# A change to a kernel

A Trainium2 kernel in raw Bass for eight cores. Each change is traced through the code before it is run; then its result is given, and at the end why.

## The inputs

From the reference program:

~~~python
D_MODEL = 1024
BATCH = 1
SEQ = 512
DEPTH = 1
N_ATTN_HEADS = 8
HEAD_DIM = 64
ATTN_WIDTH = N_ATTN_HEADS * HEAD_DIM
MOBA_BLOCK = 256
MOBA_TOPK = 3
MOBA_Q_BLOCK = 64
N_SGU_GROUPS = 8
SGU_GROUP_DIM = 64
SGU_WIDTH = N_SGU_GROUPS * SGU_GROUP_DIM
SGU_CHUNK = 128
D_FF = 2816
CONV_WIDTH = 3
N_MOD = 6
EPS = 1e-6
IN_WIDTH = 3 * ATTN_WIDTH + 2 * SGU_WIDTH + 2 * D_MODEL
kernel_name = 'hybrid_moba_gmlp_convffn_adaln'
_drawn_inputs = setup_inputs
def setup_inputs(seed: int = 0) -> dict:
    key = jax.random.key(seed)
    ks = jax.random.split(key, 18)
    def nrm(k, shape, scale):
        return jax.random.normal(k, shape, jnp.float32) * scale
    L = DEPTH
    return {
        'x': nrm(ks[0], (BATCH, SEQ, D_MODEL), 1.0),
        'c': nrm(ks[1], (BATCH, D_MODEL), 1.0),
        'w_mod': nrm(ks[2], (L, D_MODEL, N_MOD * D_MODEL), 0.5 * D_MODEL ** -0.5),
        'b_mod': nrm(ks[3], (L, N_MOD * D_MODEL), 0.02),
        'g_mix': 1.0 + nrm(ks[4], (L, D_MODEL), 0.05),
        'w_in': nrm(ks[5], (L, D_MODEL, IN_WIDTH), D_MODEL ** -0.5),
        'g_sgu': 1.0 + nrm(ks[6], (L, SGU_WIDTH), 0.05),
        'w_sgu_s': nrm(ks[7], (L, N_SGU_GROUPS, SGU_CHUNK, SGU_CHUNK), SGU_CHUNK ** -0.5),
        'b_sgu_s': 1.0 + nrm(ks[8], (L, N_SGU_GROUPS, SGU_CHUNK), 0.1),
        'w_attn_br': nrm(ks[9], (L, ATTN_WIDTH, D_MODEL), ATTN_WIDTH ** -0.5),
        'w_sgu_br': nrm(ks[10], (L, SGU_WIDTH, D_MODEL), SGU_WIDTH ** -0.5),
        'w_out': nrm(ks[11], (L, D_MODEL, D_MODEL), D_MODEL ** -0.5),
        'g_ffn': 1.0 + nrm(ks[12], (L, D_MODEL), 0.05),
        'w_up': nrm(ks[13], (L, D_MODEL, 2 * D_FF), D_MODEL ** -0.5),
        'w_conv': nrm(ks[14], (L, CONV_WIDTH, 2 * D_FF), CONV_WIDTH ** -0.5),
        'b_conv': nrm(ks[15], (L, 2 * D_FF), 0.02),
        'w_down': nrm(ks[16], (L, D_FF, D_MODEL), D_FF ** -0.5),
        'g_final': 1.0 + nrm(ks[17], (D_MODEL,), 0.05),
    }
def setup_inputs(seed=0):
    import zlib
    import numpy as np
    out = dict(_drawn_inputs(seed))
    spreads = {}
    factors = {'b_mod': 2.904,
     'g_mix': 6.102,
     'g_sgu': 8.0,
     'b_sgu_s': 5.113,
     'g_ffn': 4.069,
     'b_conv': 8.0}
    for name, (base, spread) in spreads.items():
        noise = np.random.default_rng([zlib.crc32(name.encode()), seed]).standard_normal(out[name].shape)
        drawn = base * np.exp(spread * noise) if base else spread * noise
        out[name] = jnp.asarray(drawn.astype(out[name].dtype))
    for name, factor in factors.items():
        out[name] = (out[name] * factor).astype(out[name].dtype)
    return out
~~~

## The kernel

This version passes the check below. Parts that the changes do not touch are left out, as marked.

~~~python
from contextlib import ExitStack
import concourse.bass as bass
from concourse import mybir
P = 128
CORES = 8
D_MODEL, SEQ, HEADS, HEAD_DIM = 1024, 512, 8, 64
WIDTH = HEADS * HEAD_DIM
GROUPS, CHUNK = 8, 128
D_FF = 2816
EPS = 1e-6
KC = D_MODEL // P
WC = WIDTH // P
FC = D_FF // P
TT = SEQ // P
OWN = SEQ // CORES
HALO = 2
ROWS = OWN + HALO
WINDOW = CHUNK + OWN
FIRST = WINDOW - ROWS
LATER = WINDOW - P
N = 512
MASKED = -3.0e38
TILE = 2 * N
BLOCKS = TILE // P
T_KV = 0
T_Q = T_KV + KC
T_VS = T_Q + WC
T_U = T_VS + KC // 2
T_GATES = T_U + WC
T_BRANCH = T_GATES + 2 * KC
T_OUT = T_BRANCH + 2 * KC // 2
T_UP = T_OUT + KC
UP_GROUPS = FC // 2
BEHIND = 2
UP_AT = [T_UP + 4 * g + 2 * max(0, g - BEHIND) for g in range(UP_GROUPS)]
DOWN_AT = [UP_AT[g + BEHIND] + 4 if g + BEHIND < UP_GROUPS else UP_AT[-1] + 6 + 2 * (g + BEHIND - UP_GROUPS)
           for g in range(UP_GROUPS)]
TILES = T_UP + 3 * FC
PAIR = 2
SLOTS = 16
UNDER_WAY = 5
SHIFT_M, SCALE_M, GATE_M, SHIFT_F, SCALE_F, GATE_F = (KC * n for n in range(6))
MODS = [at + k for k in range(KC) for at in (SCALE_M, SHIFT_M)]
MODS += [at + k for at in (GATE_M, SCALE_F, SHIFT_F, GATE_F) for k in range(KC)]
STREAM = []
late = iter(range(2 * KC, 6 * KC))
def more(*what, mods=0):
    STREAM.extend([*what, *(("mod", next(late)) for _ in range(mods))])
# ... lines 49 to 61 left out
PLACE = {what: n for n, what in enumerate(STREAM)}
UP_BANKS = (0, 1, 6, 7)
OUT_BANKS = (2, 3, 7)
DOWN_BANK, OWN_BANK, GATE_BANK, GAIN_BANK = 2, 3, 4, 5
LAST = 2
LAST_BANKS = (GATE_BANK, GAIN_BANK, 0)
PARTS = [slice(0, N // 2), slice(N // 2, 3 * N // 4), slice(3 * N // 4, N)]
HALVES = [slice(n * N // 2, (n + 1) * N // 2) for n in range(2)]
C_BMOD = 0
C_GMIX = C_BMOD + 6 * KC
C_GFFN = C_GMIX + KC
C_WCONV = C_GFFN + KC
C_BCONV = C_WCONV + 3 * 2 * FC
C_GSGU = C_BCONV + 2 * FC
C_GFINAL = C_GSGU + WC
C_KEEP = C_GFINAL + KC
C_ROW = C_KEEP + 1
N_COLS = C_ROW + 1
F32 = mybir.dt.float32
ALU = mybir.AluOpType
ACT = mybir.ActivationFunctionType
def decoder_slice(nc, xT, cols_in, c_in, stream, w_near, w_far, few_in, out):
    with ExitStack() as ctx:
        def sem(name):
            return ctx.enter_context(nc.semaphore(name))
        def sb(name, shape):
            return ctx.enter_context(nc.sbuf_tensor(name, shape, F32))
# ... lines 89 to 92 left out
        vs = sb("vs", [P, 2, WIDTH])
        vs_squares = sb("vs_squares", [P, 2, WIDTH])
        spatial = sb("spatial", [P, 2, GROUPS + 1, ROWS])
# ... lines 96 to 107 left out
        small = sb("small", [P, 24])
# ... lines 109 to 123 left out
        pair = sb("pair", [P, P])
        bank = [ctx.enter_context(nc.psum_tensor(f"bank{n}", [P, N], F32)) for n in range(8)]
        def square(k):
            return (kT, v)[k // WC][:, k % WC]
        def turned(b):
            return bank[b][:, :WC * ROWS].rearrange("p (c r) -> p c r", r=ROWS)
        def out_bank(c):
            return bank[OUT_BANKS[c % 3]][:, :ROWS]
        diagonal = kT.rearrange("p c (n q) -> p (c n) q", q=P)
        own_tok, gate_tok, gain_tok, final = (v[:, n] for n in range(4))
# ... lines 134 to 136 left out
        x_landed = [sem(f"x_landed{n}") for n in range(4)]
        sgu_landed = sem("sgu_landed")
        few_landed = sem("few_landed")
        few_spread = sem("few_spread")
# ... lines 141 to 150 left out
        c_spread = sem("c_spread")
        c_ready = sem("c_ready")
        own_saved = sem("own_saved")
        squared = sem("squared")
        summed_four = sem("summed_four")
        squares_summed = sem("squares_summed")
        root_ready = sem("root_ready")
        normed = sem("normed")
        mod_ready = sem("mod_ready")
        h_ready = sem("h_ready")
        kv_done = sem("kv_done")
        k_ready = sem("k_ready")
        v_ready = sem("v_ready")
        qT_ready = sem("qT_ready")
        vs_ready = sem("vs_ready")
        vs_mean_ready = sem("vs_mean_ready")
        vs_root_ready = sem("vs_root_ready")
        vs_normed = sem("vs_normed")
        spatial_masked = sem("spatial_masked")
        u_ready = sem("u_ready")
        spatial_done = sem("spatial_done")
        gated = sem("gated")
        scores_done = sem("scores_done")
        scores_masked = sem("scores_masked")
        exp_done = sem("exp_done")
        probs_ready = sem("probs_ready")
        probs_turned = sem("probs_turned")
        probsT_ready = sem("probsT_ready")
        heads_done = sem("heads_done")
        attn_ready = sem("attn_ready")
        gate_ready = sem("gate_ready")
# ... lines 182 to 193 left out
        down_in = sem("down_in")
        pair_built = sem("pair_built")
        diagonal_ready = sem("diagonal_ready")
        spread_done = sem("spread_done")
# ... lines 198 to 202 left out
        def wait_landed(engine, what):
            entry = PLACE[what] // PAIR
            engine.wait_ge(landed[entry % SLOTS], 16 * (entry // SLOTS + 1))
        def wait_tiles(engine, t):
            engine.wait_ge(tile_done, t)
        def lies_at(what):
            place = PLACE[what]
            return ring[:, place // PAIR % SLOTS, place % PAIR * TILE:(place % PAIR + 1) * TILE]
        def tile_at(t):
            return lies_at(("tile", t))
        block = ctx.enter_context(nc.Block())
        @block.sync
        def _(sp):
            def load_x(n):
                chunks = slice(n * KC // 4, (n + 1) * KC // 4)
                sp.dma_start(h[:, chunks], xT[n]).then_inc(x_landed[n], 16)
            def load(entry):
                if entry >= SLOTS:
                    for of, m in STREAM[(entry - SLOTS) * PAIR:(entry - SLOTS + 1) * PAIR]:
                        sp.wait_ge(mod_used if of == "mod" else tile_done, m + 1)
                if entry >= UNDER_WAY:
                    sp.wait_ge(landed[(entry - UNDER_WAY) % SLOTS], 16 * ((entry - UNDER_WAY) // SLOTS + 1))
                slot = entry % SLOTS
                if entry < len(STREAM) // PAIR - 1:
                    sp.dma_start(ring[:, slot], stream[:, entry]).then_inc(landed[slot], 16)
                else:
                    for n, part in enumerate((slice(0, TILE), *(slice(TILE + 2 * p.start, TILE + 2 * p.stop) for p in PARTS))):
                        sp.dma_start(ring[:, slot, part], stream[:, entry, part]).then_inc(last_landed[n], 16)
            sp.dma_start(c_act[:1], c_in).then_inc(c_landed, 16)
            for n in range(4):
                load_x(n)
            sp.dma_start(cols[:], cols_in).then_inc(cols_landed, 16)
            for entry in range(len(STREAM) // PAIR):
                if entry == PLACE["tile", T_Q] // PAIR:
                    sp.dma_start(spatial[:, 0], w_near).then_inc(sgu_landed, 16)
                    sp.dma_start(spatial[:LATER, 1], w_far).then_inc(sgu_landed, 16)
                    sp.dma_start(few[:], few_in).then_inc(few_landed, 16)
                load(entry)
            for n in range(2):
                sp.wait_ge(out_ready[n], 1)
                sp.dma_start(out[:, HALVES[n]], final[:, HALVES[n]]).then_inc(out_landed, 16)
            sp.wait_ge(out_landed, 32)
        @block.gpsimd
        def _(pool):
            pool.memset(eps[:], EPS).then_inc(consts_built, 1)
            pool.memset(ones[:], 1.0).then_inc(consts_built, 1)
            pool.wait_ge(consts_built, 2)
            pool.affine_select(out=ident[:], in_=ones[:], compare_op=ALU.is_equal, fill=0.0, base=0,
                               pattern=[[-1, P]], channel_multiplier=1).then_inc(consts_built, 1)
            for n in range(4):
                pool.wait_ge(x_landed[n], 16)
            pool.tensor_copy(own[:], h[:, :, FIRST:WINDOW]).then_inc(own_saved, 1)
            pool.wait_ge(consts_built, 3)
            for n, source in enumerate((ident, pair)):
                if n:
                    pool.wait_ge(pair_built, n)
                pool.affine_select(out=pair[:], in_=source[:], compare_op=ALU.not_equal, fill=1.0, base=OWN * (1 - 2 * n),
                                   pattern=[[-1, P]], channel_multiplier=1).then_inc(pair_built, 1)
            halves_at = dict(pattern=[[1, P]], fill=0.0, compare_op=ALU.is_ge)
            pool.affine_select(out=half_of[:], in_=ones[:2], base=0, channel_multiplier=-(P // 2), **halves_at).then_inc(half_built, 1)
# ... lines 263 to 266 left out
            pool.wait_ge(cols_landed, 16)
            for of, (source, at) in enumerate(((cols, C_GFINAL), (mod, GATE_F))):
                pool.wait_ge(mod_ready, KC + 2 + of)
                for c in range(KC):
                    pool.tensor_scalar(diagonal[:, of * KC + c], ident[:], source[:, at + c:at + c + 1], None, ALU.mult) \
                        .then_inc(diagonal_ready, 1)
        @block.scalar
        def _(act):
            for k in range(0, KC, 2):
                act.wait_ge(x_landed[k // 2], 16)
                act.activation(square(k), h[:, k], ACT.Square).then_inc(squared, 1)
                if k >= WC:
                    n = (k - WC) // 2
                    act.wait_ge(c_spread, n + 1)
                    act.activation(c_act[:, n * N:(n + 1) * N], bank[1 + n][:], ACT.Silu).then_inc(c_ready, 1)
            act.wait_ge(squares_summed, 1)
            act.wait_ge(consts_built, 1)
            act.activation(rstd[:], bank[0][:], ACT.Sqrt, scale=1.0 / D_MODEL, bias=eps[:]).then_inc(root_ready, 1)
            for k in range(KC):
                act.wait_ge(normed, k + 1)
                act.wait_ge(mod_ready, k + 1)
                act.activation(h[:, k], h[:, k], ACT.Identity, scale=gain[:, 0, k:k + 1],
                               bias=mod[:, SHIFT_M + k:SHIFT_M + k + 1]).then_inc(h_ready, 1)
            for c in range(WC):
                act.wait_ge(kv_done, c + 1)
                act.copy(kT[:, c], bank[c][:]).then_inc(k_ready, 1)
            act.wait_ge(few_spread, 2)
            act.copy(bias[:], turned(1)).then_inc(bias_saved, 1)
            wait_tiles(act, T_VS)
            act.activation(qT[:], turned(2), ACT.Copy, scale=HEAD_DIM ** -0.5).then_inc(qT_ready, 1)
            wait_tiles(act, T_U)
            act.activation(vs[:, 0], bank[4][:], ACT.Gelu_apprx_tanh).then_inc(vs_ready, 1)
            act.activation(vs[:LATER, 1], bank[5][:LATER], ACT.Gelu_apprx_tanh).then_inc(vs_ready, 1)
            wait_tiles(act, T_GATES)
            act.activation(u[:], turned(6), ACT.Gelu_apprx_tanh).then_inc(u_ready, 1)
            act.wait_ge(vs_mean_ready, 1)
            act.activation(small[:, 4:6], small[:, 2:4], ACT.Sqrt).then_inc(vs_root_ready, 1)
            for i in range(1 + WC):
                if i:
                    for e in range(2):
                        act.wait_ge(probs_turned, 2 * (i - 1) + e + 1)
                        if i > 1:
                            act.wait_ge(heads_done, i - 1)
                        act.copy(probsT[:, e], turned(2 + e)).then_inc(probsT_ready, 1)
                    wait_tiles(act, T_GATES + WC * i)
                    act.activation(gates[:, (i - 1) * WC:i * WC], turned(4 + (i - 1) % 2), ACT.Tanh, scale=0.5) \
                        .then_inc(gate_ready, 1)
                if i < WC:
                    for e in range(2):
                        act.wait_ge(scores_masked, 2 * i + e + 1)
                        act.activation(probs[:, e], probs[:, e], ACT.Exp, scale=-1.0, bias=small[:ROWS, 8 + e:9 + e],
                                       accum_out=small[:ROWS, 10 + e:11 + e]).then_inc(exp_done, 1)
            act.wait_ge(heads_done, WC)
            act.copy(attn[:], turned(7)).then_inc(attn_ready, 1)
            def load_root():
                act.activation(small[:1, 19:20], eps[:1], ACT.Sqrt)
            load_root()
            for c in range(KC):
                act.wait_ge(mixed_in, c + 1)
                act.activation(own_squares[:, c], own[:, c], ACT.Square).then_inc(own_squared, 1)
            act.wait_ge(own_summed, 1)
            act.activation(own_rstd[:, 0], bank[5][:, :ROWS], ACT.Sqrt, scale=1.0 / D_MODEL, bias=eps[:]) \
                .then_inc(own_root_ready, 1)
            act.wait_ge(own_scaled, 2)
# ... lines 331 to 334 left out
            def begin_conv(g):
                wait_tiles(act, UP_AT[g] + 4)
                if g >= 3:
                    act.wait_ge(glu_ready, g - 2)
                for j in range(4):
                    at = 2 * g + j % 2 + j // 2 * FC
                    act.activation(conv[:, g % 3, j], turned(UP_BANKS[g % 4])[:, j, HALO:], ACT.Identity,
                                   scale=cols[:, C_WCONV + 2 * 2 * FC + at:C_WCONV + 2 * 2 * FC + at + 1],
                                   bias=cols[:, C_BCONV + at:C_BCONV + at + 1]).then_inc(conv_begun, 1)
            def silu(g):
                act.wait_ge(conv_done, g + 1)
                act.activation(conv[:, g % 3, :2], conv[:, g % 3, :2], ACT.Silu).then_inc(silu_done, 1)
            for g in range(UP_GROUPS + 1):
# ... lines 348 to 353 left out
                for at, spread, to, b in ((5, KC, own_tok, OWN_BANK), (6, KC, gain_tok, GAIN_BANK), (9, 2 * KC, gate_tok, GATE_BANK)):
                    if g == at:
                        act.wait_ge(spread_done, spread)
                        act.copy(to, bank[b][:]).then_inc(spread_saved, 1)
            load_root()
            for n, part in enumerate(PARTS):
# ... lines 360 to 365 left out
            act.wait_ge(rstd_ready, 1)
            act.activation(final[:, HALVES[1]], scaled[:, HALVES[1]], ACT.Copy, scale=small[:, 15:16]).then_inc(out_ready[1], 1)
        @block.vector
        def _(dve):
            order = [0]
            def then(ins):
                order[0] += 1
                ins.then_inc(dve_order, 1)
                dve.wait_ge(dve_order, order[0])
            summed = [0]
            def sum_mods(count):
                for i in range(summed[0], summed[0] + count):
                    wait_landed(dve, ("mod", i))
                    w = lies_at(("mod", i))
                    dve.tensor_tensor_reduce(w, w, c_act[:], 1.0, 0.0, ALU.mult, ALU.add, mod_sum[:, MODS[i]:MODS[i] + 1]) \
                        .then_inc(mod_used, 1)
                summed[0] += count
            def add_bias(at, width):
                dve.wait_ge(mod_used, summed[0])
                return dve.tensor_tensor(mod[:, at:at + width], mod_sum[:, at:at + width],
                                         cols[:, C_BMOD + at:C_BMOD + at + width], ALU.add)
            def find_gain(n, at, g_at, k, width):
                return dve.scalar_tensor_tensor(out=gain[:, n, k:k + width], in0=mod[:, at + k:at + k + width], scalar=1.0,
                                                in1=cols[:, g_at + k:g_at + k + width], op0=ALU.add, op1=ALU.mult)
            def early_mod(k):
                sum_mods(2)
                add_bias(SHIFT_M + k, 1)
                then(add_bias(SCALE_M + k, 1))
                find_gain(0, SCALE_M, C_GMIX, k, 1).then_inc(mod_ready, 1)
            for pair in range(KC // 2):
                k = 2 * pair
                dve.wait_ge(x_landed[pair], 16)
                then(dve.tensor_tensor(square(k + 1), h[:, k + 1], h[:, k + 1], ALU.mult))
                dve.wait_ge(squared, pair + 1)
                ins = dve.tensor_tensor(square(k), square(k), square(k + 1), ALU.add)
                if pair % 2:
                    then(ins)
                    dve.tensor_tensor(square(k - 2), square(k - 2), square(k), ALU.add).then_inc(summed_four, 1)
            dve.wait_ge(c_ready, 2)
            dve.wait_ge(cols_landed, 16)
            early_mod(0)
            dve.wait_ge(root_ready, 1)
            then(dve.reciprocal(rstd[:], rstd[:]))
            dve.wait_ge(own_saved, 1)
            for k in range(KC):
                dve.tensor_tensor(h[:, k], h[:, k], rstd[:], ALU.mult).then_inc(normed, 1)
                if k + 1 < KC:
                    early_mod(k + 1)
            sum_mods(12)
            for n in range(TT):
                if n < TT - 1:
                    dve.wait_ge(kv_done, WC + n + 1)
                else:
                    wait_tiles(dve, T_Q)
                dve.tensor_copy(v[:, n], bank[4 + n][:]).then_inc(v_ready, 1)
            sum_mods(4)
            dve.wait_ge(few_spread, 1)
            dve.tensor_scalar(mask[:], bank[0][:ROWS], cols[:ROWS, C_ROW:C_ROW + 1], MASKED, ALU.is_gt, ALU.mult) \
                .then_inc(mask_built, 1)
            dve.wait_ge(sgu_landed, 16 * 2)
            for n, rows in enumerate((P, LATER)):
                weights, counts = spatial[:rows, n, :GROUPS], spatial[:rows, n, GROUPS:]
                dve.tensor_tensor(weights, weights, counts.broadcast_to([rows, GROUPS, ROWS]), ALU.mult).then_inc(spatial_masked, 1)
            dve.wait_ge(mask_built, 1)
            def find_vs_mean():
                then(dve.memset(small[:, 0:2], 1.0))
                for n, rows in enumerate((P, LATER)):
                    dve.wait_ge(vs_ready, n + 1)
                    then(dve.tensor_tensor_reduce(vs_squares[:rows, n], vs[:rows, n], vs[:rows, n], 1.0, 0.0,
                                                  ALU.mult, ALU.add, small[:rows, n:n + 1]))
                dve.tensor_scalar(small[:, 2:4], small[:, 0:2], 1.0 / WIDTH, EPS, ALU.mult, ALU.add) \
                    .then_inc(vs_mean_ready, 1)
            def norm_vs():
                dve.wait_ge(vs_root_ready, 1)
                then(dve.reciprocal(small[:, 6:8], small[:, 4:6]))
                for n, rows in enumerate((P, LATER)):
                    dve.tensor_scalar(vs[:rows, n], vs[:rows, n], small[:rows, 6 + n:7 + n], None, ALU.mult) \
                        .then_inc(vs_normed, 1)
            def mask_scores(i):
                for e in range(2):
                    n = 2 * i + e
                    dve.wait_ge(scores_done, n + 1)
                    if i:
                        dve.wait_ge(probs_turned, n - 1)
                    dve.tensor_tensor_reduce(probs[:, e], bank[e][:ROWS], mask[:], -1.0, -MASKED, ALU.add, ALU.min,
                                             small[:ROWS, 8 + e:9 + e]).then_inc(scores_masked, 1)
            def norm_probs(i):
                for e in range(2):
                    dve.wait_ge(exp_done, 2 * i + e + 1)
                    then(dve.reciprocal(small[:ROWS, 20 + e:21 + e], small[:ROWS, 10 + e:11 + e]))
                    dve.tensor_scalar(probs[:, e], probs[:, e], small[:ROWS, 20 + e:21 + e], None, ALU.mult) \
                        .then_inc(probs_ready, 1)
            find_vs_mean()
            norm_vs()
            for i in range(WC):
                mask_scores(i)
                norm_probs(i)
                sum_mods(2)
                if i == 1:
                    dve.wait_ge(spatial_done, 1)
                    dve.wait_ge(u_ready, 1)
                    for c in range(WC):
                        ins = dve.scalar_tensor_tensor(out=mixed[:, c], in0=turned(6)[:, c],
                                                       scalar=cols[:, C_GSGU + c:C_GSGU + c + 1], in1=bias[:, c],
                                                       op0=ALU.mult, op1=ALU.add)
                    then(ins)
                    dve.tensor_tensor(u[:], u[:], mixed[:], ALU.mult).then_inc(gated, 1)
            add_bias(SHIFT_F, KC).then_inc(mod_ready, 1)
            add_bias(GATE_M, KC)
            then(add_bias(SCALE_F, KC))
            find_gain(1, SCALE_F, C_GFFN, 0, KC).then_inc(mod_ready, 1)
            then(dve.tensor_scalar(mod[:, GATE_M:GATE_M + KC], mod[:, GATE_M:GATE_M + KC], 0.5, None, ALU.mult))
            dve.wait_ge(gate_ready, WC)
            for n in range(2):
                half = slice(n * WC, (n + 1) * WC)
                wait_tiles(dve, T_BRANCH + 2 * (n + 1))
                dve.scalar_tensor_tensor(out=merged[:, half], in0=gates[:, KC + n * WC:KC + (n + 1) * WC], scalar=1.0,
                                         in1=turned(n), op0=ALU.add, op1=ALU.mult)
            for n in range(2):
                half = slice(n * WC, (n + 1) * WC)
                wait_tiles(dve, T_BRANCH + KC // 2 + 2 * (n + 1))
                then(dve.scalar_tensor_tensor(out=gates[:, half], in0=gates[:, half], scalar=1.0, in1=turned((4, 6)[n]),
                                              op0=ALU.add, op1=ALU.mult))
                dve.tensor_tensor(merged[:, half], merged[:, half], gates[:, half], ALU.add).then_inc(merged_ready, 1)
            for c in range(KC):
                wait_tiles(dve, T_OUT + c + 1)
                dve.scalar_tensor_tensor(out=own[:, c], in0=out_bank(c), scalar=mod[:, GATE_M + c:GATE_M + c + 1], in1=own[:, c],
                                         op0=ALU.mult, op1=ALU.add).then_inc(mixed_in, 1)
            dve.wait_ge(own_root_ready, 1)
            then(dve.reciprocal(own_rstd[:], own_rstd[:]))
            dve.wait_ge(mixed_in, KC)
            for n in (1, 0):
                half = slice(n * WC, (n + 1) * WC)
                dve.tensor_tensor(h2[:, half], own[:, half], own_rstd[:].broadcast_to([P, WC, ROWS]), ALU.mult) \
                    .then_inc(own_scaled, 2 - n)
            dve.wait_ge(own_scaled, 3)
            for k in range(WC):
                ins = dve.tensor_scalar(h2[:, k], h2[:, k], gain[:, 1, k:k + 1], mod[:, SHIFT_F + k:SHIFT_F + k + 1],
                                        ALU.mult, ALU.add)
            then(ins)
            dve.tensor_scalar(h2[:, :WC, :HALO], h2[:, :WC, :HALO], cols[:, C_KEEP:C_KEEP + 1], None, ALU.mult) \
# ... lines 507 to 510 left out
            def add_taps(g):
                for tap in (1, 0):
                    if tap:
                        dve.wait_ge(conv_begun, 4 * (g + 1))
                    for j in range(4):
                        at = C_WCONV + tap * 2 * FC + 2 * g + j % 2 + j // 2 * FC
                        ins = dve.scalar_tensor_tensor(out=conv[:, g % 3, j], in0=turned(UP_BANKS[g % 4])[:, j, tap:tap + OWN],
                                                       scalar=cols[:, at:at + 1], in1=conv[:, g % 3, j],
                                                       op0=ALU.mult, op1=ALU.add)
                        if tap and j == 3:
                            then(ins)
                ins.then_inc(conv_done, 1)
            def gate_glu(g):
                dve.wait_ge(silu_done, g + 1)
                dve.tensor_tensor(glu[:, 2 * g:2 * g + 2], conv[:, g % 3, :2], conv[:, g % 3, 2:], ALU.mult) \
                    .then_inc(glu_ready, 1)
# ... lines 527 to 539 left out
            then(dve.tensor_tensor(final, bank[DOWN_BANK][:], gate_tok, ALU.mult))
            dve.tensor_tensor(own_tok, own_tok, final, ALU.add).then_inc(summed_but_last, 1)
            dve.wait_ge(summed_but_last, 1)
            for n, part in enumerate(PARTS):
                dve.wait_ge(last_done, n + 1)
                then(dve.tensor_tensor(final[:, part], bank[LAST_BANKS[n]][:, :part.stop - part.start], gate_tok[:, part], ALU.mult))
                dve.tensor_tensor(final[:, part], final[:, part], own_tok[:, part], ALU.add).then_inc(down_in, 1)
            for n, part in enumerate(PARTS):
                dve.wait_ge(down_in, n + 1)
                ins = dve.tensor_tensor(scaled[:, part], final[:, part], gain_tok[:, part], ALU.mult)
            then(ins)
            dve.wait_ge(own_root_ready, 2)
            dve.reciprocal(small[:, 15:16], small[:, 16:17]).then_inc(rstd_ready, 1)
            dve.wait_ge(rstd_ready, 1)
            dve.tensor_scalar(final[:, HALVES[0]], scaled[:, HALVES[0]], small[:, 15:16], None, ALU.mult).then_inc(out_ready[0], 1)
        @block.tensor
        def _(pe):
            def halves(to, w, moving, first, last):
                for e in range(2):
                    at = slice(P // 2 * e, P // 2 * (e + 1))
                    ins = pe.matmul(to[at], w[:, at], moving, start=first, stop=last)
                return ins
            def dense(to, t, first, blocks, moving):
                for b in range(blocks):
                    at = slice((first + b) * P, (first + b + 1) * P)
                    ins = halves(to, tile_at(t)[:, at], moving(b), b == 0, b == blocks - 1)
                return ins
            def own_h(k):
                return h[:, k, FIRST:WINDOW]
            def of(source):
                return lambda k: source[:, k]
            def turn(source, in_bank):
                for c in range(WC):
                    ins = pe.transpose(turned(in_bank)[:, c], source[:, c * P:(c + 1) * P], ident[:ROWS, :ROWS])
                return ins
            pe.wait_ge(consts_built, 2)
            pe.wait_ge(c_landed, 16)
            for n in range(2):
                pe.matmul(bank[1 + n][:], ones[:1], c_act[:1, n * N:(n + 1) * N], start=True, stop=True).then_inc(c_spread, 1)
            for n in range(2):
                pe.wait_ge(summed_four, n + 1)
                ins = pe.matmul(bank[0][:], ones[:], square(4 * n), start=n == 0, stop=n == 1)
            ins.then_inc(squares_summed, 1)
            pe.wait_ge(c_ready, 2)
            pe.wait_ge(root_ready, 1)
            for k in range(KC):
# ... lines 586 to 589 left out
                for c in range(WC):
                    ins = pe.matmul(bank[c][:], w[:, c * P:(c + 1) * P], h[:, k], start=k == 0, stop=k == KC - 1)
                    if k == KC - 1:
                        ins.then_inc(kv_done, 1)
                for n in range(TT):
                    ins = pe.matmul(bank[4 + n][:], h[:, k, n * P:(n + 1) * P], w[:, N:], start=k == 0, stop=k == KC - 1)
                    if k == KC - 1 and n < TT - 1:
                        ins.then_inc(kv_done, 1)
                ins.then_inc(tile_done, 1)
            pe.wait_ge(few_landed, 16)
            pe.wait_ge(k_ready, 2)
            pe.wait_ge(half_built, 2)
            pe.matmul(bank[0][:ROWS], ones[:1, :ROWS], few[:1, WC * ROWS:], start=True, stop=True).then_inc(few_spread, 1)
            pe.matmul(bank[1][:, :WC * ROWS], half_of[:], few[:, :WC * ROWS], start=True, stop=True).then_inc(few_spread, 1)
            pe.wait_ge(k_ready, 3)
            for c in range(WC):
                wait_landed(pe, ("tile", T_Q + c))
                dense(turned(2)[:, c], T_Q + c, 0, BLOCKS, own_h).then_inc(tile_done, 1)
            pe.wait_ge(v_ready, 2)
            for j in range(KC // 2):
                wait_landed(pe, ("tile", T_VS + j))
                for half in range(2):
                    k, w = 2 * j + half, tile_at(T_VS + j)[:, half * N:(half + 1) * N]
                    pe.matmul(bank[4][:], h[:, k, :P], w, start=k == 0, stop=k == KC - 1)
                    ins = pe.matmul(bank[5][:LATER], h[:, k, P:WINDOW], w, start=k == 0, stop=k == KC - 1)
                ins.then_inc(tile_done, 1)
            def score(p):
                for e in range(2):
                    rows = slice(64 * e, 64 * e + 64)
                    if p:
                        pe.wait_ge(scores_masked, 2 * p - 1 + e)
                    pe.matmul(bank[e][:ROWS], qT[rows, p], kT[rows, p], start=True, stop=True).then_inc(scores_done, 1)
            def turn_probs(p):
                for e in range(2):
                    n = 2 * p + e
                    pe.wait_ge(probs_ready, n + 1)
                    if p:
                        pe.wait_ge(probsT_ready, n - 1)
                    turn(probs[:, e], 2 + e).then_inc(probs_turned, 1)
            def weigh_values(p):
                pe.wait_ge(probsT_ready, 2 * p + 2)
                for e in range(2):
                    head = slice((2 * p + e) * HEAD_DIM, (2 * p + e + 1) * HEAD_DIM)
                    for n in range(TT):
                        ins = pe.matmul(turned(7)[64 * e:64 * e + 64, p], v[:, n, head], probsT[:, e, n],
                                        start=n == 0, stop=n == TT - 1)
                ins.then_inc(heads_done, 1)
            def mix_tokens():
                pe.wait_ge(vs_normed, 2)
                pe.wait_ge(spatial_masked, 2)
                pe.wait_ge(u_ready, 1)
                for g in range(GROUPS):
                    at = slice(g * HEAD_DIM, (g + 1) * HEAD_DIM)
                    to = turned(6)[64 * (g % 2):64 * (g % 2) + 64, g // 2]
                    pe.matmul(to, vs[:, 0, at], spatial[:, 0, g], start=True, stop=False)
                    ins = pe.matmul(to, vs[:LATER, 1, at], spatial[:LATER, 1, g], start=False, stop=True)
                ins.then_inc(spatial_done, 1)
            pe.wait_ge(k_ready, WC)
            pe.wait_ge(qT_ready, 1)
            pe.wait_ge(mask_built, 1)
            pe.wait_ge(bias_saved, 1)
            score(0)
            pe.wait_ge(v_ready, TT)
            for c in range(WC):
                wait_landed(pe, ("tile", T_U + c))
                dense(turned(6)[:, c], T_U + c, 0, BLOCKS, own_h).then_inc(tile_done, 1)
            pe.wait_ge(vs_ready, 2)
            pe.wait_ge(consts_built, 3)
            for i in range(WC):
                if i:
                    score(i)
                if i >= 2:
                    pe.wait_ge(gate_ready, i - 1)
                for j in range(WC):
                    t = T_GATES + i * WC + j
                    wait_landed(pe, ("tile", t))
                    dense(turned(4 + i % 2)[:, j], t, 0, BLOCKS, own_h).then_inc(tile_done, 1)
                    if i and j == 0:
                        turn_probs(i - 1)
                    if i and j == 2:
                        weigh_values(i - 1)
                    if i == 1 and j == 1:
                        mix_tokens()
            def branch(t, to, source):
                wait_landed(pe, ("tile", t))
                dense(to[:, t % 2 * 2], t, 0, WC, of(source))
                dense(to[:, t % 2 * 2 + 1], t, WC, WC, of(source)).then_inc(tile_done, 1)
            pe.wait_ge(scores_masked, 2 * WC)
            pe.wait_ge(gated, 1)
            for j in range(KC // 2):
                branch(T_BRANCH + j, turned(j // 2), u)
                if j == 0:
                    turn_probs(WC - 1)
# ... lines 683 to 688 left out
            def merged_part(k):
                pe.wait_ge(merged_ready, k // WC + 1)
                return merged[:, k]
# ... lines 692 to 696 left out
            for c in range(KC):
                pe.wait_ge(own_squared, c + 1)
                ins = pe.matmul(bank[5][:, :ROWS], ones[:], own_squares[:, c], start=c == 0, stop=c == KC - 1)
            ins.then_inc(own_summed, 1)
            def h2_part(k):
                pe.wait_ge(h2_ready, k // WC + 1)
                return h2[:, k]
            def by_tokens(b, c):
                return bank[b][c // WC * OWN:(c // WC + 1) * OWN, c % WC * P:(c % WC + 1) * P]
            def spread_own_and_gain(c):
                pe.wait_ge(diagonal_ready, c + 1)
                pe.matmul(by_tokens(OWN_BANK, c), own[:, c, HALO:], ident[:], start=True, stop=True)
                pe.matmul(by_tokens(GAIN_BANK, c), ones[:, :OWN], diagonal[:, c], start=True, stop=True).then_inc(spread_done, 1)
            def spread_gate(c):
                pe.wait_ge(diagonal_ready, KC + c + 1)
                pe.matmul(by_tokens(GATE_BANK, c), ones[:, :OWN], diagonal[:, KC + c], start=True, stop=True).then_inc(spread_done, 1)
            def down(g):
                pe.wait_ge(glu_ready, g + 1)
                for n in range(2):
                    f, t = 2 * g + n, DOWN_AT[g] + n
                    wait_landed(pe, ("tile", t))
                    for e in range(2):
                        ins = pe.matmul(bank[DOWN_BANK][OWN * e:OWN * (e + 1)], glu[:, f], tile_at(t)[:, e * N:(e + 1) * N],
                                        start=f == 0, stop=f == FC - 2 * LAST - 1)
                    ins.then_inc(tile_done, 1)
# ... lines 722 to 740 left out
            for f in range(FC - 2 * LAST, FC):
# ... lines 742 to 757 left out
                if t < TILES - 1:
                    ins.then_inc(tile_done, 1)
            pe.wait_ge(pair_built, 2)
            for n in range(len(PARTS)):
                pe.wait_ge(own_squared, KC + n + 1)
                ins = pe.matmul(bank[OWN_BANK][:, :1], pair[:], small[:, 12 + n:13 + n], start=n == 0, stop=n == len(PARTS) - 1)
            ins.then_inc(own_summed, 1)
def kernel(**inputs):
# ... lines 766 to 768 left out
    def a(name):
        return np.asarray(inputs[name])
    def columns(rows):
        return rows.reshape(-1, P).T
    def by_rows(w):
        k, n = w.shape
        return w.reshape(k // (2 * P), 2, P, n // N, N).transpose(3, 0, 2, 1, 4).reshape(-1, P, TILE)
    def by_outputs(w):
        k, n = w.shape
        blocks = w.reshape(k // P, P, n // P, P).transpose(2, 0, 1, 3).reshape(-1, BLOCKS, P, P)
        return blocks.transpose(0, 2, 1, 3).reshape(-1, P, TILE)
    w_in, w_up = a("w_in")[0], a("w_up")[0]
    q, k, v, u, vs = (w_in[:, n * WIDTH:(n + 1) * WIDTH] for n in range(5))
    up = np.stack([w_up[:, :D_FF].reshape(D_MODEL, UP_GROUPS, 2 * P), w_up[:, D_FF:].reshape(D_MODEL, UP_GROUPS, 2 * P)],
                  axis=2).reshape(D_MODEL, 2 * D_FF)
    tiles = np.concatenate([
        np.concatenate([k, v], axis=1).reshape(KC, P, TILE), by_outputs(q), by_rows(vs), by_outputs(u),
        by_outputs(w_in[:, 5 * WIDTH:]), by_outputs(a("w_sgu_br")[0]), by_outputs(a("w_attn_br")[0]),
        by_outputs(a("w_out")[0]), np.empty((3 * FC, P, TILE), np.float32)])
    for g in range(UP_GROUPS):
        tiles[UP_AT[g]:UP_AT[g] + 4] = by_outputs(up)[4 * g:4 * (g + 1)]
        tiles[DOWN_AT[g]:DOWN_AT[g] + 2] = a("w_down")[0].reshape(FC, P, TILE)[2 * g:2 * (g + 1)]
    last = tiles[DOWN_AT[-LAST]:].reshape(2 * LAST, P, 2, N)
    tiles[DOWN_AT[-LAST]:] = np.concatenate([last[..., part].reshape(2 * LAST, P, -1) for part in PARTS], axis=2)
    w_modT = a("w_mod")[0].T.reshape(6 * KC, P, D_MODEL)
    shared = {
        "c": a("c"),
        "stream": np.stack([w_modT[MODS[n]] if kind == "mod" else tiles[n] for kind, n in STREAM])
                    .reshape(-1, PAIR, P, TILE).transpose(2, 0, 1, 3).reshape(P, -1, PAIR * TILE),
    }
    per_channel = [columns(a(n).reshape(-1)) for n in ("b_mod", "g_mix", "g_ffn", "w_conv", "b_conv", "g_sgu", "g_final")]
    x, w_s, b_s = a("x")[0], a("w_sgu_s")[0], a("b_sgu_s")[0]
    maps = []
    for core in range(CORES):
        order = (np.arange(SEQ) + OWN * (core + 1) - WINDOW) % SEQ
        rows, window = order[FIRST:WINDOW], order[:WINDOW]
        causal = (window[:, None] // CHUNK == rows[None] // CHUNK) & (window[:, None] <= rows[None])
        keep = causal.astype(np.float32)
        w_window = np.concatenate([w_s[:, rows % CHUNK][:, :, window % CHUNK].transpose(2, 0, 1), keep[:, None]], axis=1)
        maps.append({
            "xT": x[order].T.reshape(4, KC // 4, P, SEQ).transpose(0, 2, 1, 3),
            "columns": np.concatenate([*per_channel, np.full((P, 1), core > 0, np.float32),
                                       np.resize(rows, (P, 1)).astype(np.float32)], axis=1),
            **shared,
            "w_near": w_window[:P], "w_far": w_window[P:],
            "few_in": np.concatenate([b_s[:, rows % CHUNK].reshape(WC, 2, ROWS).transpose(1, 0, 2).reshape(2, -1),
                                   np.stack([order, order])], axis=1).astype(np.float32),
        })
    names = ["xT", "columns", "c", "stream", "w_near", "w_far", "few_in"]
    shared = {name: np.ascontiguousarray(value) for name, value in shared.items()}
    maps = [{name: shared[name] if name in shared else np.ascontiguousarray(m[name]) for name in names} for m in maps]
    nc = bacc.Bacc("TRN2", target_bir_lowering=False, num_devices=CORES, dynamic_dma_scratch_size=1024)
    aps = [nc.dram_tensor(name, maps[0][name].shape, mybir.dt.from_np(maps[0][name].dtype), kind="ExternalInput").ap()
           for name in names]
    out = nc.dram_tensor("out", (P, N), F32, kind="ExternalOutput").ap()
    decoder_slice(nc, *aps, out)
    r = run_bass_kernel_spmd(nc, maps, core_ids=list(range(CORES)))
    return np.concatenate([r.results[n]["out"].reshape(2, OWN, N).transpose(1, 0, 2).reshape(OWN, D_MODEL) for n in range(CORES)])[None]
~~~

## The check

Each version is built for the chip and then run in the instruction-level simulator with its race detector on. The run must end, and the outputs must be finite and agree with the reference within bounds. A version can fail by a data race, a semaphore race, a deadlock, NaN or inf, wrong values, a read of memory that it has not written, or a refusal by the build. The simulator fills memory that was never written with NaN and refuses most reads of bytes that still belong to an earlier tile.

## Change 1, to the kernel above

~~~diff
--- before.py
+++ after.py
@@ -163,6 +163,8 @@
         v_ready = sem("v_ready")
         qT_ready = sem("qT_ready")
         vs_ready = sem("vs_ready")
+        vs_summed = sem("vs_summed")
+        vs_paired = sem("vs_paired")
         vs_mean_ready = sem("vs_mean_ready")
         vs_root_ready = sem("vs_root_ready")
         vs_normed = sem("vs_normed")
@@ -235,7 +237,7 @@
             for entry in range(len(STREAM) // PAIR):
                 if entry == PLACE["tile", T_Q] // PAIR:
                     sp.dma_start(spatial[:, 0], w_near).then_inc(sgu_landed, 16)
-                    sp.dma_start(spatial[:LATER, 1], w_far).then_inc(sgu_landed, 16)
+                    sp.dma_start(spatial[:, 1, :GROUPS // 2 + 1], w_far).then_inc(sgu_landed, 16)
                     sp.dma_start(few[:], few_in).then_inc(few_landed, 16)
                 load(entry)
             for n in range(2):
@@ -296,10 +298,10 @@
             act.activation(qT[:], turned(2), ACT.Copy, scale=HEAD_DIM ** -0.5).then_inc(qT_ready, 1)
             wait_tiles(act, T_U)
             act.activation(vs[:, 0], bank[4][:], ACT.Gelu_apprx_tanh).then_inc(vs_ready, 1)
-            act.activation(vs[:LATER, 1], bank[5][:LATER], ACT.Gelu_apprx_tanh).then_inc(vs_ready, 1)
+            act.activation(vs[:, 1, :WIDTH // 2], bank[5][:, :WIDTH // 2], ACT.Gelu_apprx_tanh).then_inc(vs_ready, 1)
             wait_tiles(act, T_GATES)
             act.activation(u[:], turned(6), ACT.Gelu_apprx_tanh).then_inc(u_ready, 1)
-            act.wait_ge(vs_mean_ready, 1)
+            act.wait_ge(vs_mean_ready, 2)
             act.activation(small[:, 4:6], small[:, 2:4], ACT.Sqrt).then_inc(vs_root_ready, 1)
             for i in range(1 + WC):
                 if i:
@@ -423,23 +425,25 @@
             dve.tensor_scalar(mask[:], bank[0][:ROWS], cols[:ROWS, C_ROW:C_ROW + 1], MASKED, ALU.is_gt, ALU.mult) \
                 .then_inc(mask_built, 1)
             dve.wait_ge(sgu_landed, 16 * 2)
-            for n, rows in enumerate((P, LATER)):
-                weights, counts = spatial[:rows, n, :GROUPS], spatial[:rows, n, GROUPS:]
-                dve.tensor_tensor(weights, weights, counts.broadcast_to([rows, GROUPS, ROWS]), ALU.mult).then_inc(spatial_masked, 1)
+            for n, groups in enumerate((GROUPS, GROUPS // 2)):
+                weights, counts = spatial[:, n, :groups], spatial[:, n, groups:groups + 1]
+                dve.tensor_tensor(weights, weights, counts.broadcast_to([P, groups, ROWS]), ALU.mult).then_inc(spatial_masked, 1)
             dve.wait_ge(mask_built, 1)
             def find_vs_mean():
-                then(dve.memset(small[:, 0:2], 1.0))
-                for n, rows in enumerate((P, LATER)):
+                for n, width in enumerate((WIDTH, WIDTH // 2)):
                     dve.wait_ge(vs_ready, n + 1)
-                    then(dve.tensor_tensor_reduce(vs_squares[:rows, n], vs[:rows, n], vs[:rows, n], 1.0, 0.0,
-                                                  ALU.mult, ALU.add, small[:rows, n:n + 1]))
-                dve.tensor_scalar(small[:, 2:4], small[:, 0:2], 1.0 / WIDTH, EPS, ALU.mult, ALU.add) \
-                    .then_inc(vs_mean_ready, 1)
+                    part = vs[:, n, :width]
+                    dve.tensor_tensor_reduce(vs_squares[:, n, :width], part, part, 1.0, 0.0, ALU.mult, ALU.add, small[:, n:n + 1]) \
+                        .then_inc(vs_summed, 1)
+                dve.wait_ge(vs_summed, 2)
+                dve.wait_ge(vs_paired, 1)
+                for n, total in enumerate((small[:, :1], bank[5][:, :1])):
+                    dve.tensor_scalar(small[:, 2 + n:3 + n], total, 1.0 / WIDTH, EPS, ALU.mult, ALU.add).then_inc(vs_mean_ready, 1)
             def norm_vs():
                 dve.wait_ge(vs_root_ready, 1)
                 then(dve.reciprocal(small[:, 6:8], small[:, 4:6]))
-                for n, rows in enumerate((P, LATER)):
-                    dve.tensor_scalar(vs[:rows, n], vs[:rows, n], small[:rows, 6 + n:7 + n], None, ALU.mult) \
+                for n, width in enumerate((WIDTH, WIDTH // 2)):
+                    dve.tensor_scalar(vs[:, n, :width], vs[:, n, :width], small[:, 6 + n:7 + n], None, ALU.mult) \
                         .then_inc(vs_normed, 1)
             def mask_scores(i):
                 for e in range(2):
@@ -462,7 +466,7 @@
                 norm_probs(i)
                 sum_mods(2)
                 if i == 1:
-                    dve.wait_ge(spatial_done, 1)
+                    dve.wait_ge(spatial_done, 2)
                     dve.wait_ge(u_ready, 1)
                     for c in range(WC):
                         ins = dve.scalar_tensor_tensor(out=mixed[:, c], in0=turned(6)[:, c],
@@ -611,7 +615,9 @@
                 for half in range(2):
                     k, w = 2 * j + half, tile_at(T_VS + j)[:, half * N:(half + 1) * N]
                     pe.matmul(bank[4][:], h[:, k, :P], w, start=k == 0, stop=k == KC - 1)
-                    ins = pe.matmul(bank[5][:LATER], h[:, k, P:WINDOW], w, start=k == 0, stop=k == KC - 1)
+                    for e in range(2):
+                        ins = pe.matmul(bank[5][LATER * e:LATER * (e + 1), :N // 2], h[:, k, P:WINDOW], w[:, e * N // 2:(e + 1) * N // 2],
+                                        start=k == 0, stop=k == KC - 1)
                 ins.then_inc(tile_done, 1)
             def score(p):
                 for e in range(2):
@@ -642,7 +648,12 @@
                     at = slice(g * HEAD_DIM, (g + 1) * HEAD_DIM)
                     to = turned(6)[64 * (g % 2):64 * (g % 2) + 64, g // 2]
                     pe.matmul(to, vs[:, 0, at], spatial[:, 0, g], start=True, stop=False)
-                    ins = pe.matmul(to, vs[:LATER, 1, at], spatial[:LATER, 1, g], start=False, stop=True)
+                    e, of_half = divmod(g, GROUPS // 2)
+                    ins = pe.matmul(to, vs[LATER * e:LATER * (e + 1), 1, of_half * HEAD_DIM:(of_half + 1) * HEAD_DIM],
+                                    spatial[LATER * e:LATER * (e + 1), 1, of_half], start=False, stop=True)
+                    if g == GROUPS // 2 - 1:
+                        ins.then_inc(spatial_done, 1)
+                        pe.wait_ge(spatial_done, 1)
                 ins.then_inc(spatial_done, 1)
             pe.wait_ge(k_ready, WC)
             pe.wait_ge(qT_ready, 1)
@@ -660,10 +671,16 @@
                     score(i)
                 if i >= 2:
                     pe.wait_ge(gate_ready, i - 1)
+                if i == 1:
+                    pe.wait_ge(vs_mean_ready, 2)
                 for j in range(WC):
                     t = T_GATES + i * WC + j
                     wait_landed(pe, ("tile", t))
                     dense(turned(4 + i % 2)[:, j], t, 0, BLOCKS, own_h).then_inc(tile_done, 1)
+                    if not i and j == 2:
+                        pe.wait_ge(pair_built, 2)
+                        pe.wait_ge(vs_summed, 2)
+                        pe.matmul(bank[5][:, :1], pair[:], small[:, 1:2], start=True, stop=True).then_inc(vs_paired, 1)
                     if i and j == 0:
                         turn_probs(i - 1)
                     if i and j == 2:
@@ -810,7 +827,8 @@
             "columns": np.concatenate([*per_channel, np.full((P, 1), core > 0, np.float32),
                                        np.resize(rows, (P, 1)).astype(np.float32)], axis=1),
             **shared,
-            "w_near": w_window[:P], "w_far": w_window[P:],
+            "w_near": w_window[:P],
+            "w_far": np.concatenate([w_window[P:, [*range(n, n + GROUPS // 2), GROUPS]] for n in (0, GROUPS // 2)]),
             "few_in": np.concatenate([b_s[:, rows % CHUNK].reshape(WC, 2, ROWS).transpose(1, 0, 2).reshape(2, -1),
                                    np.stack([order, order])], axis=1).astype(np.float32),
         })
~~~

### Trace

1. The hunks in order.
 - Semaphores `vs_summed` and `vs_paired` are added.
 - The `w_far` DMA now fills `spatial[:, 1, :5]` on 128 partitions.
 - ACT writes `vs[:, 1, :256]` from `bank[5][:, :256]` and waits for `vs_mean_ready` 2.
 - DVE masks 8 groups in slot 0 and 4 in slot 1, with counts at index 8 and 4.
 - `find_vs_mean` loses its memset, sums into `small[:, 0:2]`, and reads `bank[5][:, :1]`. `norm_vs` covers 512 and 256 columns.
 - DVE waits for `spatial_done` 2.
 - The PE value matmul for bank 5 splits in two by `e`.
 - `mix_tokens` reads partitions 64e and adds a wait after group 3.
 - The gate loop gains a `vs_mean_ready` wait and a pair matmul into bank 5.
 - The host repacks `w_far`.

2. Constants: OWN is 64, ROWS 66, WINDOW 192, FIRST 126 and LATER 64. Host: `w_window` is [192, 9, 66]. `w_window[P:, [0,1,2,3,8]]` is [64, 5, 66], and so is the list [4,5,6,7,8]. Their concatenation is [128, 5, 66], the shape of `spatial[:, 1, :5]`. The mask reads weights 0..3 and counts 4 on all 128 partitions, all landed by `sgu_landed` 32. Indices 5..8 of slot 1 stay unwritten. Does anything printed read them? `of_half` is at most 3, so nothing does.

3. Value matmul, k=0, 3 and 7. The stationary operand is `h[:, k, 128:192]`, 64 columns. e=0 takes w columns 0..255 to partitions 0..63, and e=1 takes 256..511 to partitions 64..127. Could the e=1 start clear e=0's bits? The Trainium skill's PSUM page puts the zero region at bank × written quadrants; e=0 covers quadrants 0-1 and e=1 quadrants 2-3, so they are independent. Both contract over all 128 rows and differ only in column tile, which may share a bank. The old contents of bank 5 leave under `v_ready` 2, which precedes the loop.

4. ACT reads `bank[5][:, :256]` after `wait_tiles(act, T_U)`, when all 128 partitions are written. PE then goes on to `score(0)` in banks 0 and 1 and after that to the U tiles in bank 6. The new layout is: partition 64e+t holds token 128+t, channels 256e..256e+255.

5. Sums. The memset is gone, along with its `then`. Is any cell of `small[:, 0:2]` unwritten? Both reductions now cover 128 partitions, so none is. The two reductions write disjoint cells and disjoint `vs_squares` slots. `dve.wait_ge(vs_summed, 2)` needs both increments before column 0 is read. PE waits for the same value before reading column 1.

6. The pair matrix. The first `affine_select` starts from `ident` and fills 1 where 64 + p - q = 0; the second fills where -64 + p - q = 0. The result has ones at p=q and p=q±64, symmetric. The matmul gives `small[q,1] + small[q±64,1]`, the full 512-channel sum for the token, on both halves. `pair_built` 2 is awaited. Its operands are fp32, 128×128 by 128×1, into one PSUM column, which is legal for TensorE.

7. Bank 5 ownership around it. ACT's value read ends before `vs_ready` 2, which PE awaits ahead of the loop, and DVE's sum also follows it. PE writes column 0 at i=0, j=2. The DVE read waits for `vs_paired` 1. Could PE collide with that read? At i=0 the remaining dense is bank 4 and `score(1)` uses banks 0 and 1. Bank 5 is next written at i=1, after `pe.wait_ge(vs_mean_ready, 2)`, and the second increment belongs to the bank 5 read. ACT reads bank 6 for u meanwhile. No overlap remains.

8. DVE's means: n=0 takes `small[:, :1]`, n=1 takes the PSUM column; each is one tensor input with an SBUF output, legal. ACT's Sqrt over `small[:, 2:4]` waits for 2, so both columns are finished. The reciprocal is followed by `then`. `norm_vs` scales slot 1 on all partitions by column 7, the right token's value. Each of these waits needs every increment of its semaphore, so no alternative increment can satisfy it.

9. Cycle check. PE at i=0, j=2 waits for DVE's sums; these need `vs_ready` 2 from ACT, which needs tiles up to T_U, and also DVE's earlier waits on the few and sgu data, already fed by PE or DMA, and on its own mask. DVE then waits for PE's pair matmul, ahead of `mask_scores(0)` and the loop's `sum_mods(2)`. Does the DMA of tile T_GATES+2 need a mod not yet consumed? DVE has consumed 32 mods before `find_vs_mean`. A load waits only on the entry 16 earlier, 32 stream items back. The STREAM lines are left out. Before T_GATES+2 there are 20 tiles plus about 32 mods, so the item 32 back is an early projection tile or mod, if the order follows use. ACT's wait for 2 comes after u; at i=0, PE through j=2 needs nothing from ACT beyond `vs_ready`. `score(1)` needs DVE's masks, which follow `vs_root_ready`, and ACT reaches that. At i=1 the PE wait is already being met. No cycle appears.

10. `mix_tokens`. Group 0: K=128 start, then K=64 on partitions 0..63, `of_half` 0. Group 3: e=0, `of_half` 3, increment 1, PE waits for 1. Group 4: e=1, `of_half` 0, both operands at partition 64. Group 7: e=1, `of_half` 3, increment 2. Channels for group 4 are 256..319, stored at columns 0..63 of the upper half, and the host put group 4 there too. Values match.

11. Row tiles in bank 6. The PSUM page says that two writes from different row tiles of one tiling mode into one bank × quadrant collide. The K=64 writes of groups 0..3 use row 0 and those of groups 4..7 use row 64. Is the switch ordered? `pe.wait_ge(spatial_done, 1)` waits on the completion of group 3's last matmul, and MATMULs complete in order, so all row-0 writes are done. Within group 4, a K=128 matmul precedes a row-64 one: the modes differ and the rows overlap, outside that measured collision. Accumulation follows the group's own start, and no other start intervenes.

12. `spatial_done` waits: PE's 1 can be met only by the first increment, since the second is issued after that wait. DVE's 2 needs both before it reads bank 6. The skipped clear of earlier groups' bits harms nothing, because each group closes before the next starts.

13. Forecast: the arithmetic, shapes and orders close. The riskiest new access is the row-64 accumulation into bank 6 after row-0 work, closed by the `spatial_done` 1 wait; the next is the bank 5 pair column, closed by `vs_mean_ready` 2. A small doubt remains over how the checker treats K=128 beside row tile 64, and over the unseen stream order. A pass is expected.

Verdict before the run: it passes the check (chance of passing: 84 in 100).

### Result

The version passed the check. It also gave the right result on a Trainium2 chip.

## Why change 1 passed

A near version failed with a data race:

~~~text
PsumBankConflict: PSUM bank conflict (core 0): PE WRITE(bank6) and the earlier PE WRITE(bank6) both use PSUM bank 6, partitions 0-31, and nothing orders them: the earlier instruction is PE instruction #337 and engine PE is only synchronized with PE instructions through #273. PSUM collision: two Tensor Engine matmuls from different row tiles (stationary operands at SBUF partitions 0 and 64, tiling mode 64x64) write the same PSUM bank quadrant (partitions 0-63 and 0-63) without ordering. The PE array runs different row tiles of one tiling mode concurrently; on trn2 this is NRT error 1004 (PSUM_COLLISION) at 4 or more fp32 columns per matmul and silently wrong sums at 1-2 columns.
[cut]
~~~

From that version to this one:

~~~diff
--- before.py
+++ after.py
@@ -467,5 +467,5 @@
                 sum_mods(2)
                 if i == 1:
-                    dve.wait_ge(spatial_done, 1)
+                    dve.wait_ge(spatial_done, 2)
                     dve.wait_ge(u_ready, 1)
                     for c in range(WC):
@@ -652,4 +652,7 @@
                     ins = pe.matmul(to, vs[LATER * e:LATER * (e + 1), 1, of_half * HEAD_DIM:(of_half + 1) * HEAD_DIM],
                                     spatial[LATER * e:LATER * (e + 1), 1, of_half], start=False, stop=True)
+                    if g == GROUPS // 2 - 1:
+                        ins.then_inc(spatial_done, 1)
+                        pe.wait_ge(spatial_done, 1)
                 ins.then_inc(spatial_done, 1)
             pe.wait_ge(k_ready, WC)
~~~

The fault that the near version shows is in `mix_tokens`. The split makes groups 0 to 3 contract `vs[LATER * e:LATER * (e + 1), 1, ...]` from partition 0, and groups 4 to 7 from partition 64. Both sets write bank 6, and even groups share output partitions 0-63. The Trainium skill's PSUM page says that two TensorE writes from different row tiles of one tiling mode into one bank × quadrant collide. In-order completion does not cure this, and the start=True K=128 matmul between them did not count as ordering in the run.

The near version lacked the increment and wait after group 3. Its message names bank 6, partitions 0-63, stationary partitions 0 and 64 and mode 64x64. It gives PE #337 as the earlier write, with PE synchronized only through #273. The pair is likely group 2's and group 4's second matmuls; the message does not name groups.

Here `ins.then_inc(spatial_done, 1)` and `pe.wait_ge(spatial_done, 1)` at `g == GROUPS // 2 - 1` make PE wait for the last row-0 write before any row-64 write. The extra increment makes `dve.wait_ge(spatial_done, 2)` necessary: a wait for 1 would let DVE read bank 6 halfway (that combination not run). The version passed the simulator and, separately, gave the right result on a chip.

The trace in hindsight. Step 11 decided it. Step 9 is false twice: "there are 20 tiles" before T_GATES+2, but T_GATES is 20, so 22 tiles precede; and "A load waits only on the entry 16 earlier", but `load` also waits for the landing of the entry `UNDER_WAY` (5) earlier. Step 12 says "The skipped clear of earlier groups' bits", yet no clear is skipped: every group opens with start=True. None changes the verdict. Step 9's stream order rested on left-out lines. The passing run settles that no deadlock occurs, and that the checker accepts K=128 matmuls beside row-64 ones in this order; the chip result was right as well.

To carry over. When a change moves some stationary operands of matmuls into one PSUM bank quadrant to another row tile of the same tiling mode, check for a completion wait between the two row tiles. If that wait adds increments to a shared semaphore, recount every other wait on it.
